# A change to a kernel

A Trainium2 kernel in Tile. Each change is traced through the code before it is run; then its result is given, and at the end why.

## The inputs

From the reference program:

~~~python
D_MODEL = 1024
BATCH = 1
SEQ = 512
DEPTH = 2
N_A_LAYERS = DEPTH // 2
N_B_LAYERS = DEPTH - N_A_LAYERS
D_FF = 4 * D_MODEL
NORM_EPS = 1e-6
NEG = -1e30
DIFF_HEAD_DIM = 64
DIFF_HEADS = D_MODEL // (2 * DIFF_HEAD_DIM)
Q_BLOCK = 128
REL_BUCKETS = 32
REL_MAX_DIST = 128
REL_HEADS = 2 * DIFF_HEADS
NSA_HEAD_DIM = 64
NSA_HEADS = D_MODEL // NSA_HEAD_DIM
NSA_KV_HEADS = 4
NSA_GROUP = NSA_HEADS // NSA_KV_HEADS
CMP_LEN = 32
CMP_STRIDE = 16
CMP_HIDDEN = 256
SLC_LEN = 64
SLC_TOPK = 16
SLC_FORCED_LOCAL = 2
FORCE_BONUS = 1e4
WINDOW = 512
NSA_Q_BLOCK = 32
NSA_IN_COLS = NSA_HEADS * NSA_HEAD_DIM + 3 * NSA_HEADS
KV_COLS = 6 * NSA_KV_HEADS * NSA_HEAD_DIM
N_A = DEPTH // 2
N_B = DEPTH - N_A
PLE_DIM = 256
EPS = 1e-6
ROPE_THETA = 10000.0
A_HEADS = 4
A_DQK = 128
A_DV = 256
A_QK = A_HEADS * A_DQK
A_VW = A_HEADS * A_DV
A_CONV = 4
A_CHUNK = 64
A_COLS = 2 * A_QK + 3 * A_VW + 2 * A_HEADS
B_KV_HEADS = 4
B_HD = 128
DILATED_GROUPS = ((128, 1), (512, 4), (2048, 16))
def setup_inputs(seed=0):
    out = dict(first_inputs(seed))
    for name, value in second_inputs(seed + 1).items():
        if name != "x":
            out[name + "_2"] = value
    return out
def setup_inputs(seed=0):
    import zlib
    import numpy as np
    out = dict(_drawn_inputs(seed))
    spreads = {}
    factors = {'attn_norm': 5.327,
     'mlp_norm': 2.79,
     'a_subln': 6.844,
     'kv_ada_b': 6.995,
     'kv_norm': 8.0,
     'cmp_pos': 4.37,
     'final_norm': 2.691,
     'norm_kv_2': 4.522,
     'knorm_2': 8.0,
     'norm_b_2': 4.578,
     'qnorm_b_2': 8.0,
     'ple_norm_2': 5.075}
    for name, (base, spread) in spreads.items():
        noise = np.random.default_rng([zlib.crc32(name.encode()), seed]).standard_normal(out[name].shape)
        drawn = base * np.exp(spread * noise) if base else spread * noise
        out[name] = __import__('jax').numpy.asarray(drawn.astype(out[name].dtype))
    for name, factor in factors.items():
        out[name] = (out[name] * factor).astype(out[name].dtype)
    return out
~~~

## The kernel

This version passes the check below. Parts that the changes do not touch are left out, as marked.

~~~python
import math
from contextlib import ExitStack
import concourse.bass as bass
import concourse.tile as tile
from concourse import mybir
from concourse._compat import with_exitstack
import concourse._compat as _compat
def _warn_once_fixed(msg, *args, **kwargs):
    kwargs.pop("level", None)
    pass
_compat.warn_once_per_call_stack = _warn_once_fixed
_compat.log.warn_once_per_call_stack = _warn_once_fixed
# ... lines 13 to 17 left out
FT = mybir.dt.float32
FR = mybir.dt.float32r
AF = mybir.ActivationFunctionType
OP = mybir.AluOpType
AX = mybir.AxisListType
PS = bass.MemoryType.PSUM
D = 1024
T = 512
NEG = -1e30
EPS = 1e-6
# ... lines 28 to 39 stand in the diff
PIPE_C = ((0, 0, 1, 2), (2, 0, 1, 3))
GELU_A = 0.044715
GELU_B = 2.0 * math.sqrt(2.0 / math.pi)
@with_exitstack
def net_kernel(ctx, tc, A, out, dbg=None):
    nc = tc.nc
    act, dve, pe, pool = nc.scalar, nc.vector, nc.tensor, nc.gpsimd
    D_, A_, P_ = dve, act, pool
# ... lines 48 to 51 left out
    SE_B = [P_, P_, P_, P_, P_, P_, P_, P_]
    def ctile(p, shape, name, dt=FT, tag=None, bufs=None):
        return p.tile(shape, dt, name=name, tag=tag or name, bufs=bufs)
    cst = ctx.enter_context(tc.tile_pool(name="cst", bufs=1))
    xpool = ctx.enter_context(tc.tile_pool(name="xpool", bufs=1))
    wpool = ctx.enter_context(tc.tile_pool(name="wpool", bufs=5))
    work = ctx.enter_context(tc.tile_pool(name="work", bufs=10))
    tiny = ctx.enter_context(tc.tile_pool(name="tiny", bufs=24))
    psum = ctx.enter_context(tc.tile_pool(name="psum", bufs=1, space=PS))
    dram = ctx.enter_context(tc.tile_pool(name="dram", bufs=1, space=bass.MemoryType.DRAM))
    def wk():
        return work.tile([128, 512], FT, name="wk", tag="wk", bufs=10)
    def tn(n=1):
        return tiny.tile([128, n], FT, name="tn", tag="tn%d" % n, bufs=24 if n == 1 else 2 if n == 32 else 4)
    PB = {"m0": 1, "m1": 1, "s": 2, "tp": 3, "o": 1}
    RING = {"mm": ["m0", "m1"], "s": ["s"], "tp": ["tp"], "o": ["o"]}
    turn = {}
    def pt(tag):
        ring = RING[tag]
        i = turn.get(tag, 0)
        turn[tag] = i + 1
        t = ring[i % len(ring)]
        return psum.tile([128, 512], FT, name=tag, tag=t, bufs=PB[t])
    def rings(**kw):
        RING.update({k: v.split() for k, v in kw.items()})
# ... lines 77 to 81 left out
    ident = ctile(cst, [128, 128], "ident")
    nc.sync.dma_start(ident, A["k_ident"])
    onesR = ctile(cst, [128, 128], "onesR", FR)
# ... lines 85 to 87 left out
    ones = onesR.bitcast(FT)
    eps = ctile(cst, [128, 1], "eps")
    dve.memset(eps, EPS)
    one1 = ctile(cst, [128, 1], "one1")
    dve.memset(one1, 1.0)
    at = {}
# ... lines 94 to 99 left out
        at[nme] = (i, r)
        return r + n
    def stage(st):
        t = [st.tile([128, 128], FT, name="stg%d" % i, tag="stg%d" % i, bufs=1) for i in range(3)]
        for i in (0, 2):
            pool.memset(t[i], 0.0)
        def first():
# ... lines 107 to 115 left out
    vec = ctile(cst, [128, 3, 128], "vec")
# ... lines 117 to 120 left out
    def V(nme, i=0, n=8):
        a, b = at[nme]
        return vec[:, a, b + i * n:b + i * n + n]
    cact = ctile(cst, [128, 8], "cact")
# ... lines 125 to 132 left out
    act.activation(ce, ce, AF.Exp, scale=-1.0)
# ... lines 134 to 138 left out
        return wpool.tile([128, 2048], FT, name="raw", tag="raw", bufs=2)
    class Stream:
        LA = 4
        eng = dve
        def __init__(self):
            self.src, self.ready, self.cur, self.nprep = [], [], 0, 0
        def add(self, nk, ncols, mode, dmas):
            self.src.append((nk, ncols, mode, dmas, self.eng))
        def prep_next(self):
# ... lines 148 to 150 left out
            rv = raw[:, :nk * ncols].rearrange("p (k c) -> p k c", k=nk)
# ... lines 152 to 163 left out
                h = wpool.tile([128, 1024], FR, name="wh", tag="wh", bufs=5)
                l = wpool.tile([128, 1024], FR, name="wl", tag="wl", bufs=5)
# ... lines 166 to 171 left out
        def prefetch(self):
            while len(self.ready) < self.cur + self.LA and self.nprep < len(self.src):
                self.prep_next()
        def get(self, n):
            while len(self.ready) < min(self.cur + n, 10 ** 9):
                self.prep_next()
            got = self.ready[self.cur:self.cur + n]
            self.cur += n
            return got
    W = Stream()
    def wsrc(w, nk=8):
        return w.rearrange("(k p) c -> p k c", p=128)
    def add_block(w, c0, ncols=256, mode="col", nk=8, k0=0):
# ... lines 185 to 197 left out
        for c0 in range(0, 1024, n):
# ... lines 199 to 215 left out
    for hp in range(4):
# ... lines 217 to 219 left out
    W.eng = WE_AO
    add_out(A["a_w_out"][0])
    W.eng = dve
# ... lines 223 to 232 left out
    W.eng = WE_B
# ... lines 234 to 237 left out
    W.eng = WE_BO
    add_out(A["b_w_out"][0])
    W.eng = dve
# ... lines 241 to 259 left out
    W.eng = WE_C
# ... lines 261 to 263 left out
    W.eng = WE_CO
    add_out(A["w_out_b_2"][0], 3, 1)
    W.eng = WE_E
# ... lines 267 to 269 left out
    def mm3(ps, quads, start=True, stop=True, late=False):
        seq = [(q[0], q[2]) for q in quads]
        for a, b in ((1, 2), (0, 3)) if late else ((0, 3), (1, 2)):
            seq += [(q[a], q[b]) for q in quads]
        for i, (s, m) in enumerate(seq):
            pe.matmul(ps, s, m, start=start and i == 0, stop=stop and i == len(seq) - 1)
    def split(H, L, src):
        act.activation(H, src, AF.Copy)
        dve.tensor_sub(L, src, H.bitcast(FT))
    def ftile(w, hH, hL, t0, t1, evac, nk=8):
        wh, wl = w
        ps = pt("mm")
        mm3(ps[:, :t1 - t0], [(wh[:, k, :], wl[:, k, :], hH[:, k, t0:t1], hL[:, k, t0:t1]) for k in range(nk)],
            late=LT)
        evac(ps[:, :t1 - t0], t0, t1)
# ... lines 285 to 290 left out
        for ps, ev in zip(pp, evacs):
            ev(ps, 0, T)
    def vtile(ws, hH, hL, tb, evac):
        ps = pt("mm")
        t0, t1 = tb * 128, tb * 128 + 128
        quads = []
        for k in range(8):
            wh, wl = ws[k // 4]
# ... lines 299 to 301 left out
    def warm(n):
        ps = pt("o")
        for i in range(n):
            pe.matmul(ps, onesR, onesR.unsqueeze(1).to_broadcast([128, 4, 128]), start=True, stop=True)
    def out_proj(hH, hL, evac, evac_last, na=NA, nb=8 - NA):
# ... lines 307 to 313 left out
        for a, b in ((0, 256), (256, 512)):
            for ct in range(8):
                wh, wl = ws[ct * 128 // n]
                c0 = ct * 128 % n
# ... lines 318 to 320 left out
    hH = ctile(cst, [128, 8, 512], "hH", FR)
    hL = ctile(cst, [128, 8, 512], "hL", FR)
    X = {}
    def x_new():
        X["t"] = xpool.tile([128, 8, 512], FT, name="x", tag="x", bufs=1)
        return X["t"]
    xs = dram.tile([128, 8, 512], FT, name="xs", tag="xs")
    class Norm:
        def __init__(self, g=None):
            self.acc, self.R, self.g = None, None, g
            self.got = [False, False]
        def add(self, ct, t0, t1):
            src = X["t"][:, ct, t0:t1]
            i = 0 if t0 == 0 else 1
            kw = {} if self.g is None else {"scale": self.g[:, ct:ct + 1]}
            if self.acc is None:
                self.R = self.acc = work.tile([128, 512], FT, name="accn", tag="accn", bufs=2)
            if not self.got[i]:
                act.activation(self.acc[:, t0:t1], src, AF.Square, **kw)
                self.got[i] = True
                if t1 == T:
                    self.got[1] = True
            else:
                sq = wk()
                act.activation(sq[:, :t1 - t0], src, AF.Square, **kw)
                NE.tensor_add(self.acc[:, t0:t1], self.acc[:, t0:t1], sq[:, :t1 - t0])
        def total(self, t0, t1):
            ps = pt("s")[:, :t1 - t0]
            pe.matmul(ps, ones, self.acc[:, t0:t1], start=True, stop=True)
            return ps
        def fin(self, t0, t1):
            rsq(self.R[:, t0:t1], self.total(t0, t1), 1.0 / D)
        def apply(self, G, sh, t0, t1, dH=None, dL=None):
            for c in range(8):
# ... lines 355 to 359 left out
                else:
                    dve.scalar_tensor_tensor(t, x, G[:, c:c + 1], self.R[:, t0:t1], op0=OP.mult, op1=OP.mult)
                H, L = hH[:, c, t0:t1], hL[:, c, t0:t1]
                if sh is None:
                    split(H, L, t)
                else:
                    act.activation(H, t, AF.Identity, bias=sh[:, c:c + 1])
                    dve.scalar_tensor_tensor(L, t, sh[:, c:c + 1], H.bitcast(FT), op0=OP.add, op1=OP.subtract)
    def rsq(dst, src, scale):
        act.activation(dst, src, AF.Ln, scale=scale, bias=eps)
        act.activation(dst, dst, AF.Exp, scale=-0.5)
    def sigm(dst, src, keep=None):
        v = dst if keep is None else keep
        dve.tensor_scalar(v, src, -80.0, None, op0=OP.max)
        act.activation(dst, v, AF.Exp, scale=-1.0)
        act.activation(dst, dst, AF.Ln, bias=one1)
        act.activation(dst, dst, AF.Exp, scale=-1.0)
    mod = ctile(cst, [128, 112], "mod")
    def ada_src(chunk):
        if chunk < 12:
            return A["ada_w"][chunk // 6], (chunk % 6) * 1024
        return A["kv_ada_w"], (chunk - 12) * 1024
    def ada_load(st, chunk, j, kh):
        w, c0 = ada_src(chunk)
        c0 += j * 512
        raw = st.tile([128, 2048], FT, name="ar", tag="ar", bufs={"st0": 5, "st1": 1}.get(st.name, 2))
        rv = raw.rearrange("p (k c) -> p k c", k=4)
        nc.sync.dma_start(rv, wsrc(w)[:, kh * 4:kh * 4 + 4, c0:c0 + 512])
        return rv
    def ada_mac(acc, rv, k, kk):
        if kk == 0:
# ... lines 391 to 415 stand in the diff
        acc, tr = wk(), wk()
        if j == 0:
            part[chunk] = tn(32)
        for kh in range(2):
            rv = ada_load(st, chunk, j, kh)
            for k in range(4):
                ada_mac(acc, rv, k, kh * 4 + k)
        dve.transpose(out=tr, in_=acc)
        dve.tensor_reduce(part[chunk][:, 16 * j:16 * j + 16], tr.rearrange("p (b r) -> p b r", r=32), AX.X, OP.add)
        if j == 1:
            waiting.append(chunk)
    def ada_end():
        while waiting:
            chunk = waiting.pop()
            ps = pt("tp")
            pe.matmul(ps[:, :32], rep32, part[chunk], start=True, stop=True)
            for m in range(4):
                r = slice(32 * m, 32 * m + 32)
                dve.tensor_add(mod[r, chunk * 8:chunk * 8 + 8], ps[r, m:32:4], vec[r, 1, chunk * 8:chunk * 8 + 8])
    class Ada:
        def __init__(self, chunks):
            self.left = [2 * c + j for c in chunks for j in range(2)]
        def some(self, st, n=1):
# ... lines 439 to 444 left out
    def M(chunk):
        return mod[:, chunk * 8:chunk * 8 + 8]
    def gain(nme, i, chunk):
        g = ctile(cst, [128, 8], "g_%s%d" % (nme, i))
        dve.scalar_tensor_tensor(g, M(chunk), 1.0, V(nme, i), op0=OP.add, op1=OP.mult)
        return g
    x = x_new()
    bias_r = dram.tile([16, 384], FT, name="bias_r", tag="bias_r")
    nlam = ctile(cst, [128, 1], "nlam")
    lam_init = 0.8 - 0.6 * math.exp(-0.3 * 0)
    with tc.tile_pool(name="st0", bufs=1) as st:
        xsrc = A["x"].rearrange("o (tb t) d -> t (o tb) d", t=128)
        ss = tn(4)
# ... lines 458 to 463 left out
        xins = [st.tile([128, 1024], FT, name="xin", tag="xin", bufs=4) for tb in range(4)]
        for tb, xin in enumerate(xins):
# ... lines 466 to 468 left out
            for hf in range(2):
                ps = pt("tp")
                for i in range(4):
                    c0 = (hf * 4 + i) * 128
                    pe.transpose(ps[:, i * 128:i * 128 + 128], xin[:, c0:c0 + 128], ident)
                xv, pv = x[:, hf * 4:hf * 4 + 4, tb * 128:tb * 128 + 128], ps.rearrange("p (a b) -> p a b", a=4)
                if hf < XE:
                    act.activation(xv, pv, AF.Copy)
# ... lines 477 to 482 left out
        ps = pt("s")
# ... lines 484 to 486 left out
        for tb, xin in enumerate(xins):
            act.activation(xin, xin, AF.Copy, scale=ss[:, tb:tb + 1])
        ts = []
        with tc.manual_schedule(engines={mybir.EngineType.DVE, mybir.EngineType.PE}):
            def xhat(c0, c1):
                for c in range(c0, c1):
                    ps = pt(("s", "mm")[c % 2])
                    for tb, xin in enumerate(xins):
# ... lines 495 to 522 stand in the diff
                                        ap=[[0, 128], [64, 4], [1, 64]]))
        lsc = wk()[:, :128].rearrange("p (a d) -> p a d", a=2)
        lv = lamb.rearrange("p (a b) d -> p a b d", b=2)
        dve.tensor_mul(lsc, lv[:, :, 0, :], lv[:, :, 1, :])
        ls = tn(2)
        dve.tensor_reduce(ls, lsc, AX.X, OP.add)
        act.activation(ls, ls, AF.Exp)
        dve.tensor_sub(nlam, ls[:, 1:2], ls[:, 0:1])
        dve.tensor_scalar(nlam, nlam, lam_init, None, op0=OP.subtract)
    def bias_tiles(st, c0, dst):
        n = dst.shape[1]
        pool.memset(dst[:, :, 256:512], 0.0)
        nc.sync.dma_start(dst[:, :, 0:256], bass.AP(tensor=bias_r.tensor, offset=bias_r.offset + c0 * 384,
# ... lines 536 to 538 left out
        for hf in range(2):
            nc.sync.dma_start(x[:, :, hf * 256:hf * 256 + 256], xs[:, :, hf * 256:hf * 256 + 256])
    def scaled(e, f0, f1=None, eng=None):
        if eng is act:
            if f1 is not None:
                dve.tensor_mul(f0, f0, f1)
            act.activation(e, e, AF.Copy, scale=f0)
# ... lines 546 to 552 stand in the diff
        a, b = probs
        if pr == 0:
            banks = [[(a, 0), (b, 0), (b, 1)]]
        else:
            banks = [[(a, 0), (b, 0), (a, 1), (b, 1)], [(a, 2), (b, 2), (b, 3)]]
        i0 = 0
        for bank in banks:
            ps = pt("tp")
# ... lines 561 to 567 stand in the diff
            i = 2 * kb
            j = min(i + 2, n)
            out.append((kb, (2 * pr + 2 - (j - i)) * 128, H[:, i:j, :].rearrange("p b c -> p (b c)"),
                        L[:, i:j, :].rearrange("p b c -> p (b c)")))
        return out
    def pv3(o, pr, movs, vH, vL, stop=True):
        seq = []
        for kb, c0, H, L in movs:
            d = o[:, c0:2 * pr * 128 + 256]
            seq += [(d, vH(kb), H), (d, vH(kb), L), (d, vL(kb), H)]
        for i, (d, s_, m_) in enumerate(seq):
            pe.matmul(d, s_, m_, start=i == 0, stop=i == len(seq) - 1)
    def at_tiles(st, bufs=1):
        return (st.tile([128, 13, 128], FR, name="atH", tag="atH", bufs=bufs),
# ... lines 582 to 591 stand in the diff
        return sb, sm
    class Pipe:
        def __init__(self, lag, order):
            self.q, self.lag, self.order = [], lag, order
        def put(self, *parts):
            self.q.append([0, None, parts])
            self.step()
        def step(self):
            for i in self.order:
                for e in self.q:
                    if e[0] == self.lag[i] and e[2] and len(e[2]) > i and e[2][i] is not None:
# ... lines 603 to 612 left out
    def boundary(n, fin, apply):
        if not n:
            return halves(lambda a, b: (fin(a, b), apply(a, b)))
        with tc.manual_schedule(engines={mybir.EngineType.PE}):
            fin(0, 256)
            apply(0, 256)
            warm(WB)
            fin(256, 512)
            warm(n)
            apply(256, 512)
    def resid(gt, nrm=None):
        def ev(ct, ps, t0, t1):
            xv = X["t"][:, ct, t0:t1]
            if gt is None:
                dve.tensor_add(xv, ps, xv)
            else:
                dve.scalar_tensor_tensor(xv, ps, gt[:, ct:ct + 1], xv, op0=OP.mult, op1=OP.add)
            if nrm is not None:
                nrm.add(ct, t0, t1)
        return ev
    def ple_in(st, l):
# ... lines 634 to 637 left out
        for k in range(2):
            ps = pt("tp")
            for tb in range(4):
                pe.transpose(ps[:, tb * 128:tb * 128 + 128], pin[:, tb, k * 128:k * 128 + 128], ident)
            split(pH[:, k, :], pL[:, k, :], ps)
        return pH, pL
    def ple(l, pH, pL, pw):
        for ch in range(2):
            (wh, wl), = W.get(1)
            W.prefetch()
            for j in range(4):
                c0 = j * 128
                ps = pt("mm")
                if l == 0:
                    mm3(ps, [(wh[:, k, c0:c0 + 128], wl[:, k, c0:c0 + 128], pH[:, k, :], pL[:, k, :])
                             for k in range(2)])
                    act.activation(pw[:, 4 * ch + j, :], ps, AF.Copy)
                else:
                    mm3(ps, [(pH[:, k, c0:c0 + 128], pL[:, k, c0:c0 + 128], wh[:, k, :], wl[:, k, :])
                             for k in range(2)])
                    act.activation(pw[:, j, ch * 512:ch * 512 + 512], ps, AF.Copy)
    with tc.tile_pool(name="st1", bufs=1) as st:
        vsc = ctile(st, [128, 1], "vsc")
# ... lines 661 to 667 stand in the diff
                qs = st.tile([128, 2, 512], FR, name="qs", tag="qs", bufs=2)
                def ev(ps, t0, t1, qs=qs):
                    for m in range(2):
                        a, b = (m * 64, m * 64 + 64), ((1 - m) * 64, (1 - m) * 64 + 64)
# ... lines 672 to 680 stand in the diff
                kh = st.tile([128, 2, 512], FR, name="kh", tag="kh", bufs=2)
                kl = st.tile([128, 2, 512], FR, name="kl", tag="kl", bufs=2)
                def ev(ps, t0, t1, kh=kh, kl=kl):
                    for m in range(2):
                        a, b = (m * 64, m * 64 + 64), ((1 - m) * 64, (1 - m) * 64 + 64)
                        act.activation(kh[a[0]:a[1], m, :], ps[a[0]:a[1], :], AF.Copy)
# ... lines 687 to 693 stand in the diff
            vv = st.tile([128, 4, 2, 256], FR, name="vv", tag="vv", bufs=2)
            for tb in range(4):
                vtile(wv, hH, hL, tb, lambda ps, tb: split(vv[:, tb, :, 0:128], vv[:, tb, :, 128:256],
                                                           ps.rearrange("p (a b) -> p a b", a=2)))
            R["v"] = vv
            return R
        def attn(h, R, direct):
            qs = R["q", h]
            kh, kl = R["k", h]
            vv = R["v"][:, :, h % 2, :]
            bt = st.tile([128, 2, 512], FT, name="bt", tag="bt", bufs=2)
            bias_tiles(st, 2 * h, bt)
            box = {}
            def front(pr):
                got = []
                for qb in (2 * pr, 2 * pr + 1):
                    w = 128 * qb + 128
                    q0 = qb * 128
                    ee = []
                    for m in range(2):
                        s = pt("s")
                        pe.matmul(s[:, :w], qs[:, m, q0:q0 + 128], kh[:, m, :w], start=True, stop=False)
                        pe.matmul(s[:, :w], qs[:, m, q0:q0 + 128], kl[:, m, :w], start=False, stop=True)
                        ee.append(softmax_exp(s[:, :w], bt[:, m, :w], w))
                    got.append(ee)
                return got
            def norm(got):
                probs = []
                s2 = tn(2)
                for i, ee in enumerate(got):
                    r1 = tn()
                    dve.reciprocal(r1, ee[1][1])
                    dve.scalar_tensor_tensor(r1, r1, nlam, ee[0][1], op0=OP.mult, op1=OP.mult)
                    dve.scalar_tensor_tensor(s2[:, i:i + 1], ee[0][1], EPS * 128, ee[0][1], op0=OP.mult, op1=OP.mult)
                    a = ee[1][0]
                    dve.scalar_tensor_tensor(a, a, r1, ee[0][0], op0=OP.mult, op1=OP.add)
                    probs.append(a)
                return probs, s2
            def trans(pr, got):
                return pair_T(st, pr, got[0]), got[1]
            def back(pr, got):
                movs, s2 = got
# ... lines 736 to 738 left out
                for kb, c0, H, L in movs:
                    i0 = c0 // 128 - 2 * pr
                    for i in range(i0, 2):
                        c = slice((i - i0) * 128, (i - i0) * 128 + 128)
                        seq += [(o3[:, i, :], H[:, c], vv[:, kb, :]), (o3[:, i, 0:128], L[:, c], vv[:, kb, 0:128])]
                for n, (dd, s_, m_) in enumerate(seq):
# ... lines 745 to 747 left out
                act.activation(lo, o3[:, :, 128:256], AF.Copy)
                dve.tensor_add(o, o3[:, :, 0:128], lo)
                ss = tn(2)
                for i in range(2):
                    act.activation(lo[:, i, :], o[:, i, :], AF.Square, accum_out=ss[:, i:i + 1])
                dve.tensor_add(ss, ss, s2)
                act.activation(ss, ss, AF.Ln, scale=1.0 / 128)
                act.activation(ss, ss, AF.Exp, scale=-0.5)
                for i in range(2):
                    act.activation(o[:, i, :], o[:, i, :], AF.Copy, scale=ss[:, i:i + 1])
                return o
            def fin(pr, o):
                ps = pt("tp")[:, :256]
                for i in range(2):
                    pe.transpose(ps[:, i * 128:i * 128 + 128], o[:, i, :], ident)
                cs = slice(pr * 256, pr * 256 + 256)
                if direct:
                    H, L = hH[:, h, cs], hL[:, h, cs]
                    act.activation(H, ps, AF.Copy, scale=vsc)
                    dve.scalar_tensor_tensor(L, ps, vsc, H.bitcast(FT), op0=OP.mult, op1=OP.subtract)
                else:
                    act.activation(y[:, h, cs], ps, AF.Copy, scale=vsc)
            for pr in range(2):
                pipe.put(lambda pr=pr: front(pr), norm, lambda p, pr=pr: trans(pr, p), lambda m, pr=pr: back(pr, m),
                         lambda o, pr=pr: fin(pr, o))
# ... lines 773 to 778 left out
        for hp in range(4):
# ... lines 780 to 796 left out
        if dbg is not None and name in dbg:
# ... lines 798 to 800 left out
    def mlp(l, nrm, nxt, g, sh, gt, later):
        boundary(WM[2], nrm.fin, lambda a, b: nrm.apply(g, sh, a, b))
        with tc.tile_pool(name="mlp%d" % l, bufs=1) as st:
# ... lines 804 to 830 left out
            def w2(c, last):
                def one(w, ct, t0, t1):
                    ps = pt("mm")
                    wh, wl = w
# ... lines 835 to 873 left out
    with tc.tile_pool(name="st2", bufs=1) as st:
# ... lines 875 to 879 left out
        gt = ctile(st, [128, 4, 16, 2], "gt")
        gc = ctile(st, [128, 16, 4], "gc")
        with tc.tile_pool(name="st2a", bufs=1) as s2:
# ... lines 883 to 890 left out
            def ev_raw(s, gp):
                def ev(ps, t0, t1):
                    for gi in range(2):
                        g = 2 * gp + gi
                        src = ps[gi * 64:gi * 64 + 64, :]
                        pv = pos[gi * 64:gi * 64 + 64, s, :]
                        for par in range(2):
                            sv = bass.AP(tensor=src.tensor, offset=src.offset + par,
                                         ap=[list(src.ap[0]), [2, 16], [16, 31]])
                            bv = pv[:, par:32:2].unsqueeze(2).to_broadcast([64, 16, 31])
                            dve.tensor_add(Fs[s][par * 64:par * 64 + 64, :, g, :], sv, bv)
                return ev
            def ev_k(b, gp):
                def ev(ps, t0, t1):
                    for gi in range(2):
                        g = 2 * gp + gi
                        a, d = (gi * 64, gi * 64 + 64), ((1 - gi) * 64, (1 - gi) * 64 + 64)
                        act.activation(KH[a[0]:a[1], g, b, :], ps[a[0]:a[1], :], AF.Copy)
                        dve.tensor_sub(KH[d[0]:d[1], g, b, :], ps[a[0]:a[1], :],
                                       KH[a[0]:a[1], g, b, :].bitcast(FT))
# ... lines 911 to 926 left out
            def fparts():
                return [s2.tile([128, 1024], FR, name=n, tag=n, bufs=1) for n in ("FH", "FL")]
            def hidden(s):
# ... lines 930 to 932 left out
                for hf in range(2):
                    W.prefetch()
                    ws = W.get(2)
                    FH, FL = [t[:, :992].rearrange("p (k c) -> p k c", k=8) for t in fparts()]
# ... lines 937 to 996 left out
            for th in range(2):
                for b in range(2):
                    for tb in (2 * th, 2 * th + 1):
                        def ev(ps, tb, b=b):
                            pv = ps.rearrange("p (g d) -> p g d", g=4)
                            split(VB[:, b, tb, :, 0:64], VB[:, b, tb, :, 64:128], pv)
# ... lines 1003 to 1008 left out
        with tc.tile_pool(name="st2b", bufs=1) as s2:
# ... lines 1010 to 1013 left out
            def qproj(g):
                R = {}
                ws = W.get(2)
                for i in range(2):
# ... lines 1018 to 1020 left out
                    def ev(ps, t0, t1, i=i):
                        for rr in range(2):
                            q = R[2 * i + rr]
                            a, b = (rr * 64, rr * 64 + 64), ((1 - rr) * 64, (1 - rr) * 64 + 64)
                            hi = rr
                            act.activation(q[a[0]:a[1], hi, :], ps[a[0]:a[1], :], AF.Copy, scale=0.125)
                            act.activation(q[b[0]:b[1], 1 - hi, :], ps[a[0]:a[1], :], AF.Copy, scale=0.125)
                            dve.scalar_tensor_tensor(q[b[0]:b[1], hi, :], ps[a[0]:a[1], :], 0.125,
                                                     q[a[0]:a[1], hi, :].bitcast(FT), op0=OP.mult, op1=OP.subtract)
                            dve.scalar_tensor_tensor(q[a[0]:a[1], 1 - hi, :], ps[a[0]:a[1], :], 0.125,
                                                     q[a[0]:a[1], hi, :].bitcast(FT), op0=OP.mult, op1=OP.subtract)
                    ftile(ws[i], hH, hL, 0, T, ev)
                return R
            def gates():
# ... lines 1035 to 1047 left out
                dve.tensor_scalar(gtf, gtf, 1.0, None, op0=OP.add)
                dve.reciprocal(gt, gtf.rearrange("p (a h b) -> p a h b", h=16, b=3)[:, :, :, 1:3])
# ... lines 1050 to 1058 left out
                act.activation(gcf, gcf, AF.Exp, scale=-1.0)
                dve.tensor_scalar(gcf, gcf, 1.0, None, op0=OP.add)
                dve.reciprocal(gcf, gcf)
            def cmp_probs(g, R):
# ... lines 1063 to 1071 left out
                mx = tn(16)
# ... lines 1073 to 1075 left out
                sm = tn(16)
                dve.tensor_reduce(sm, v3, AX.X, OP.add)
                dve.reciprocal(sm, sm)
                def fin():
                    dve.tensor_mul(sm, sm, gc[:, :, g])
                    dve.tensor_mul(sm[:, 0:1], sm[:, 0:1], rowv)
                    dve.tensor_mul(v3, v3, sm.unsqueeze(2).to_broadcast([128, 16, 32]))
                    dve.transpose(out=sk, in_=sb)
                    PC[g] = [s2.tile([128, 512], FR, name=n, tag=n, bufs=1) for n in ("pcH", "pcL")]
                    split(*PC[g], sk)
                return fin
            PC = {}
            def attn(g, rr, R, direct, mid):
                h = 4 * g + rr
                q = R[rr]
                bt = s2.tile([128, 1, 512], FT, name="bt", tag="bt", bufs=2)
                bias_tiles(s2, h, bt)
                st_ = {}
                def begin():
                    o = st_["o"] = pt("o")
                    r0 = rr * 32
                    for i, mv in enumerate(PC[g]):
                        pe.matmul(o, VC[r0:r0 + 32, g, :], mv[r0:r0 + 32, :], start=i == 0, stop=False,
                                  tile_position=(r0, 0))
                def end():
                    o = st_["o"]
                    t = wk()
                    act.activation(t[0:64], o[64:128, :], AF.Copy)
# ... lines 1104 to 1106 left out
                        if h % 2 == 0:
                            X["yt"] = wk()
                        dst = X["yt"][p0:p0 + 64, :]
                    else:
                        dst = y[p0:p0 + 64, j, :]
                    dve.tensor_add(dst, o[0:64, :], t[0:64])
                    if direct and h % 2 == 1:
# ... lines 1114 to 1133 stand in the diff
                        begin()
                    o = st_["o"]
                    for i, (kb, c0, H, L) in enumerate(movs):
                        last = b == 1 and pr == 1 and i == len(movs) - 1
                        for mv in (H, L):
                            pe.matmul(o[:, c0:2 * pr * 128 + 256], VB[:, b, kb, g, :], mv, start=False,
                                      stop=last and mv is L)
                    if b == 1 and pr == 1:
                        end()
# ... lines 1143 to 1149 stand in the diff
            rings()
            pipe = Pipe(*PIPE_B)
            for g in range(4):
                W.prefetch()
                mid = [cmp_probs(g, cur)]
                if g == 0:
                    mid.insert(0, gates)
# ... lines 1157 to 1162 left out
                if g == 2:
                    for j in range(6):
                        split(hH[:, j, :], hL[:, j, :], y[:, j, :])
                    x_back()
            rings(mm="m0 m1", o="o", s="s", tp="tp")
            nrm = Norm()
            out_proj(hH, hL, resid(M(8)), resid(M(8), nrm))
    if check("xa1"):
        return
    g_m1 = gain("mlp_norm", 1, 10)
    nf, nrm2 = Norm(), Norm(V("final_norm"))
    mlp(1, nrm, [nf, nrm2], g_m1, M(9), M(11), Ada(ADA1))
    if check("xm1"):
        return
    g_fa = ctile(cst, [128, 8], "g_fa")
    dve.tensor_mul(g_fa, V("final_norm"), V("norm_a_2"))
    def refin(a, b):
        r1, r2, sq = nf.R[:, a:b], nrm2.R[:, a:b], wk()[:, :b - a]
        act.activation(r1, nf.total(a, b), AF.Ln, scale=1.0 / D, bias=eps)
        s2 = nrm2.total(a, b)
        act.activation(sq, r1, AF.Exp, scale=-1.0)
        act.activation(r1, r1, AF.Exp, scale=-0.5)
        dve.tensor_mul(sq, s2, sq)
        rsq(r2, sq, 1.0 / D)
        dve.tensor_mul(r2, r2, r1)
    boundary(WM[4], refin, lambda a, b: nrm2.apply(g_fa, None, a, b))
    with tc.tile_pool(name="st3", bufs=1) as st:
# ... lines 1190 to 1205 left out
        def gates():
            (gwh, gwl), = W.get(1)
            W.prefetch()
            ps = pt("mm")
            mm3(ps[:64], [(gwh[:, k, :], gwl[:, k, :], hH[:, k, :], hL[:, k, :]) for k in range(8)])
            def r4(nm):
                return wk()[0:4]
            f4, ip, t4, lf = r4("f4"), r4("ip"), r4("t4"), r4("lf")
            act.activation(f4, ps[32:36, :], AF.Copy)
# ... lines 1215 to 1235 left out
            c0, c1 = r4("c0"), r4("c1")
# ... lines 1237 to 1251 left out
        def proj(hd):
            R = {}
            ws = W.get(2)
            evs = []
            for i, nme in enumerate("qk"):
                W.prefetch()
                H = st.tile([128, 512], FR, name=nme + "H", tag=nme + "H", bufs=2)
                L = st.tile([128, 512], FR, name=nme + "L", tag=nme + "L", bufs=2)
                R[nme] = (H, L)
                def ev(ps, t0, t1, H=H, L=L, i=i):
                    cv = st.tile([128, 516], FT, name="cv", tag="cv", bufs=2)
                    ct = hd + 4 * i
                    wv = lambda j: V("conv_a_2", j)[:, ct:ct + 1]
                    dve.memset(cv[:, 0:3], 0.0)
                    act.activation(cv[:, 3:515], ps, AF.Copy)
                    t = wk()
                    dve.tensor_scalar(t, cv[:, 0:512], wv(0), None, op0=OP.mult)
                    for j in range(1, 4):
                        dve.scalar_tensor_tensor(t, cv[:, j:j + 512], wv(j), t, op0=OP.mult, op1=OP.add)
                    sg = wk()
                    sigm(sg, t, t)
                    dve.scalar_tensor_tensor(sg, t, kscale if i else 1.0, sg, op0=OP.mult, op1=OP.mult)
                    split(H, L, sg)
# ... lines 1275 to 1294 left out
            for i in range(2):
                W.prefetch()
                def ev(ps, t0, t1, i=i):
                    t = wk()
                    sigm(sz[:, i, :], ps, t)
                    dve.tensor_mul(sz[:, i, :], sz[:, i, :], t)
# ... lines 1301 to 1384 left out
    with tc.tile_pool(name="st4", bufs=1) as st:
# ... lines 1386 to 1389 left out
        def ev(ct, ps, t0, t1):
            g = wk()[:, :t1 - t0]
            sigm(g, ps)
            dve.tensor_mul(g, g, pw[:, ct, t0:t1])
            xv = X["t"][:, ct, t0:t1]
            dve.tensor_add(xv, xv, g)
            nb.add(ct, t0, t1)
# ... lines 1397 to 1410 left out
    with tc.tile_pool(name="st5", bufs=1) as st:
# ... lines 1412 to 1423 left out
        def rope_ev(H, L, g):
            def ev(ps, t0, t1):
                sq = wk()
                act.activation(sq, ps, AF.Square)
                ss = pt("s")
                pe.matmul(ss, ones, sq, start=True, stop=True)
                Rr = wk()
                rsq(Rr, ss, 1.0 / 128)
                kn = wk()
                dve.scalar_tensor_tensor(kn, ps, g, Rr, op0=OP.mult, op1=OP.mult)
                u = wk()
                dve.tensor_mul(u[64:128], kn[0:64], sinT[0:64])
                dve.tensor_mul(u[0:64], kn[64:128], sinT[64:128])
                dve.tensor_mul(kn, kn, cosT)
                dve.tensor_add(u, u, kn)
                split(H, L, u)
# ... lines 1440 to 1455 left out
        def proj(h):
            R = {}
# ... lines 1458 to 1464 left out
            def ev(ps, t0, t1):
                t = wk()
                sigm(R["z"], ps, t)
                dve.tensor_mul(R["z"], R["z"], t)
            ftile(ws[3], hH, hL, 0, T, ev)
            return R
        def attn(h, R, direct):
            box = {}
            def front(pr):
                got = []
                for qb in (2 * pr, 2 * pr + 1):
# ... lines 1476 to 1490 left out
                    nm = tn()
                    dve.tensor_reduce(nm, mx, AX.X, OP.min)
                    sm = tn(3)
# ... lines 1494 to 1498 left out
            def norm(got):
                probs = []
# ... lines 1501 to 1510 left out
            def back(pr, movs):
                if pr == 0:
                    box["o"] = pt("o")
                o = box["o"]
                pv3(o, pr, movs, lambda kb: vH[:, kb, h * 128:h * 128 + 128],
                    lambda kb: vL[:, kb, h * 128:h * 128 + 128])
                if pr == 0:
                    return
                dst = wk() if direct else y[:, h, :]
                dve.tensor_mul(dst, o, R["z"])
                if direct:
                    split(hH[:, h, :], hL[:, h, :], dst)
# ... lines 1523 to 1542 left out
    with tc.tile_pool(name="st6", bufs=1) as st:
# ... lines 1544 to 1553 left out
        for grp in range(2):
            ws = [W.get(2), W.get(2)]
            for th in range(2):
                for b in range(2):
                    for tb in (2 * th, 2 * th + 1):
                        c0 = grp * 512 + b * 256
                        def ev(ps, tb, c0=c0):
                            g = wk()[:, :256]
                            sigm(g, ps)
                            dve.tensor_mul(g, g, pw[:, tb, c0:c0 + 256])
                            dve.tensor_add(g, g, xt[:, tb, c0:c0 + 256])
                            nc.sync.dma_start(out[0, tb * 128:tb * 128 + 128, c0:c0 + 256], g)
# ... lines 1566 to 1609 left out
def kernel(**inputs):
# ... lines 1611 to 1623 left out
    for i, (shape, dtype) in enumerate(_OUTS):
        dt = _mybir.dt.from_np(_np.dtype(dtype))
        outs.append(nc.dram_tensor(f"out_{i}_dram", shape, dt, kind="ExternalOutput").ap())
# ... lines 1627 to 1630 left out
~~~

## The check

Each version is built for the chip and then run in the instruction-level simulator with its race detector on. The run must end, and the outputs must be finite and agree with the reference within bounds. A version can fail by a data race, a semaphore race, a deadlock, NaN or inf, wrong values, a read of memory that it has not written, or a refusal by the build. The simulator fills memory that was never written with NaN and refuses most reads of bytes that still belong to an earlier tile. Tile gives a tile its slot at its first write; tiles of one tag take their slots in the order in which the code first writes them, while other ready work may be reordered; a deadlock over slots is found when the kernel is built.

## Change 1, to the kernel above

~~~diff
--- before.py
+++ after.py
@@ -28,12 +28,13 @@
 NA = 4
 VT = 0
 ML = (1,)
-WM = [2, 7, 4, 0, 0, 0]
+WM = [4, 7, 4, 0, 0, 0]
 WB = 4
-N0, N1, XC, XE = 6, 6, 4, 1
+N0, N1, N2, N3, XE = 6, 6, 6, 6, 1
 LT = False
 LV = True
 NP = (3, 6)
+PT = ((0, 0),)
 ADA0, ADA1 = [5, 13, 12, 7, 6, 8, 10, 9], [11]
 PIPE_A = ((0, 1, 2, 3, 4), (1, 3, 2, 0, 4))
 PIPE_B = ((0, 1, 3, 4), (1, 2, 0, 3))
@@ -391,25 +392,30 @@
             dve.tensor_scalar(acc, rv[:, k, :], cact[:, 0:1], None, op0=OP.mult)
         else:
             dve.scalar_tensor_tensor(acc, rv[:, k, :], cact[:, kk:kk + 1], acc, op0=OP.mult, op1=OP.add)
-    def ada_first(st, chunk, j, n):
-        acc = wk()
-        rv = [ada_load(st, chunk, j, kh) for kh in range(2)]
-        for kk in range(n):
-            ada_mac(acc, rv[kk // 4], kk % 4, kk)
-        ps = pt("tp")
-        for i in range(4):
-            for kk in range(n, 8):
-                pe.matmul(ps[:, i:i + 1], rv[kk // 4][:, kk % 4, i * 128:i * 128 + 128], cact[:, kk:kk + 1],
-                          start=kk == n, stop=kk == 7)
-        if chunk == 0:
-            warm(WM[j])
-        for i in range(4):
-            pe.matmul(ps[:, 4 + i:5 + i], acc[:, i * 128:i * 128 + 128], ones[:, 0:1], start=True, stop=True)
-        m = mod[:, chunk * 8 + j * 4:chunk * 8 + j * 4 + 4]
-        def fin():
-            dve.tensor_add(m, ps[:, 0:4], vec[:, 1, chunk * 8 + j * 4:chunk * 8 + j * 4 + 4])
-            dve.tensor_add(m, ps[:, 4:8], m)
-        return fin
+    class Gemv:
+        def __init__(self, st, chunk, j):
+            self.i0 = chunk * 8 + j * 4
+            self.rv = [ada_load(st, chunk, j, kh) for kh in range(2)]
+            self.acc = None
+        def mac(self, k0, k1):
+            if k0 == 0:
+                self.acc = wk()
+            for kk in range(k0, k1):
+                ada_mac(self.acc, self.rv[kk // 4], kk % 4, kk)
+        def mul(self, n):
+            self.n, self.ps = n, pt("tp")
+            for i in range(4):
+                for kk in range(n, 8):
+                    pe.matmul(self.ps[:, i:i + 1], self.rv[kk // 4][:, kk % 4, i * 128:i * 128 + 128],
+                              cact[:, kk:kk + 1], start=kk == n, stop=kk == 7)
+        def red(self):
+            for i in range(4):
+                pe.matmul(self.ps[:, 4 + i:5 + i], self.acc[:, i * 128:i * 128 + 128], ones[:, 0:1],
+                          start=True, stop=True)
+        def fin(self):
+            m = mod[:, self.i0:self.i0 + 4]
+            dve.tensor_add(m, self.ps[:, 0:4], vec[:, 1, self.i0:self.i0 + 4])
+            dve.tensor_add(m, self.ps[:, 4:8], m)
     part, waiting = {}, []
     def ada(st, half):
         chunk, j = divmod(half, 2)
@@ -495,28 +501,64 @@
                         pe.transpose(ps[:, tb * 128:tb * 128 + 128], xin[:, c * 128:c * 128 + 128], ident)
                     ts.append(wk())
                     act.activation(ts[c], ps, AF.Copy)
-            a = ada_first(st, 1, 0, 6)
-            xhat(0, XC)
-            b = ada_first(st, 1, 1, 6)
-            xhat(XC, 8)
-            a()
-            b()
-            g0 = gain("attn_norm", 0, 1)
-            for c in range(8):
-                act.activation(ts[c], ts[c], AF.Copy, scale=g0[:, c:c + 1])
-            a = ada_first(st, 0, 0, N0)
-            b = ada_first(st, 0, 1, N1)
+            def scale(c0, c1):
+                dve.scalar_tensor_tensor(g0[:, c0:c1], M(1)[:, c0:c1], 1.0, V("attn_norm", 0)[:, c0:c1],
+                                         op0=OP.add, op1=OP.mult)
+                for c in range(c0, c1):
+                    act.activation(ts[c], ts[c], AF.Copy, scale=g0[:, c:c + 1])
+            def shift(c0, c1):
+                for c in range(c0, c1):
+                    H, L, sh = hH[:, c, :], hL[:, c, :], M(0)[:, c:c + 1]
+                    act.activation(H, ts[c], AF.Identity, bias=sh)
+                    dve.scalar_tensor_tensor(L, ts[c], sh, H.bitcast(FT), op0=OP.add, op1=OP.subtract)
+            def products(i, c0, c1, **k):
+                wh, wl = first_w[i]
+                mm3(first[i], [(wh[:, c, :], wl[:, c, :], hH[:, c, :], hL[:, c, :]) for c in range(c0, c1)], **k)
+            g0 = ctile(cst, [128, 8], "g0")
+            a1 = Gemv(st, 1, 0)
             W.prep_next()
+            a0 = Gemv(st, 0, 0)
+            a1.mac(0, N1)
+            a1.mul(N1)
+            xhat(0, 4)
+            a1.red()
+            a0.mac(0, 2)
+            a1.fin()
+            scale(0, 4)
+            a0.mac(2, N0)
+            a0.mul(N0)
+            xhat(4, 8)
+            warm(WM[0])
+            a0.red()
+            a0.fin()
+            shift(0, 4)
+            first = [pt("mm"), pt("mm"), pt("s"), pt("s")]
+            first_w = W.get(2)
+            W.prep_next()
+            b1 = Gemv(st, 1, 1)
+            b0 = Gemv(st, 0, 1)
             nc.sync.dma_start(bias_r, brow)
-            for c in range(8):
-                if c % 4 == 0:
-                    (b if c else a)()
-                H, L, sh = hH[:, c, :], hL[:, c, :], M(0)[:, c:c + 1]
-                act.activation(H, ts[c], AF.Identity, bias=sh)
-                dve.scalar_tensor_tensor(L, ts[c], sh, H.bitcast(FT), op0=OP.add, op1=OP.subtract)
+            first_w = first_w + W.get(2)
+            for i in range(2):
+                products(i, 0, 4, stop=False)
+            b1.mac(0, N3)
+            products(2, 0, 4, stop=False)
+            b1.mul(N3)
+            b1.red()
+            b0.mac(0, 2)
+            b1.fin()
+            scale(4, 8)
+            products(3, 0, 4, stop=False)
+            b0.mac(2, N2)
+            b0.mul(N2)
+            warm(WM[1])
+            b0.red()
+            b0.fin()
+            shift(4, 8)
+            for i in range(4):
+                products(i, 4, 8, start=False)
             for i, s_ in ((0, stA), (2, stC)):
                 vec_T(i, s_)
-            W.prefetch()
     def lam():
         lamb = wk()[:, :256].rearrange("p (a d) -> p a d", a=4)
         nc.sync.dma_start(lamb, bass.AP(tensor=A["a_lambda"].tensor, offset=A["a_lambda"].offset,
@@ -546,7 +588,7 @@
         else:
             (eng or pool).tensor_scalar(e, e, f0, f1, op0=OP.mult, **({} if f1 is None else {"op1": OP.mult}))
         return e
-    def pair_T(st, pr, probs):
+    def pair_T(st, pr, probs, nsa=False):
         n = (3, 7)[pr]
         H = st.tile([128, n, 128], FR, name="aH%d" % pr, tag="aH%d" % pr, bufs=2 - pr)
         L = st.tile([128, n, 128], FR, name="aL%d" % pr, tag="aL%d" % pr, bufs=2 - pr)
@@ -561,7 +603,14 @@
             for i, (e, kb) in enumerate(bank):
                 pe.transpose(ps[:, i * 128:i * 128 + 128], e[:, kb * 128:kb * 128 + 128], ident)
             m = len(bank)
-            split(H[:, i0:i0 + m, :], L[:, i0:i0 + m, :], ps[:, :m * 128].rearrange("p (b c) -> p b c", c=128))
+            p3 = ps[:, :m * 128].rearrange("p (b c) -> p b c", c=128)
+            if nsa and (pr, i0) in PT:
+                f = wk()[:, :m * 128].rearrange("p (b c) -> p b c", c=128)
+                act.activation(f, p3, AF.Copy)
+                act.activation(H[:, i0:i0 + m, :], p3, AF.Copy)
+                pool.tensor_sub(L[:, i0:i0 + m, :], f, H[:, i0:i0 + m, :].bitcast(FT))
+            else:
+                split(H[:, i0:i0 + m, :], L[:, i0:i0 + m, :], p3)
             i0 += m
         out = []
         for kb in range(2 * pr + 2):
@@ -582,10 +631,11 @@
                 st.tile([128, 13, 128], FR, name="atL", tag="atL", bufs=bufs))
     def at_mov(t, kb):
         return t[:, 4 * kb:3 * kb + 4, :].rearrange("p b c -> p (b c)")
-    def softmax_exp(s_ps, bias, w):
+    def softmax_exp(s_ps, bias, w, sm=None):
         bias = bass.AP(tensor=bias.tensor, offset=bias.offset + w - 1, ap=[list(bias.ap[0]), [-1, w]])
         sb = wk()[:, :w]
-        nm, sm = tn(), tn()
+        nm = tn()
+        sm = tn() if sm is None else sm
         dve.tensor_tensor_reduce(out=sb, in0=s_ps, in1=bias, scale=-1.0, scalar=3e38, op0=OP.add, op1=OP.min,
                                  accum_out=nm)
         act.activation(sb, sb, AF.Exp, scale=-1.0, bias=nm, accum_out=sm)
@@ -661,7 +711,7 @@
         dve.tensor_scalar(vsc, V("a_subln", 0, 1), 1.0 - lam_init, None, op0=OP.mult)
         def qkv(hp):
             R = {}
-            wq = W.get(2)
+            wq = first_w[:2] if hp == 0 else W.get(2)
             for i in range(2):
                 W.prefetch()
                 h = 2 * hp + i
@@ -672,9 +722,9 @@
                         act.activation(qs[a[0]:a[1], m, :], ps[a[0]:a[1], :], AF.Copy, scale=0.125)
                         dve.scalar_tensor_tensor(qs[b[0]:b[1], m, :], ps[a[0]:a[1], :], 0.125,
                                                  qs[a[0]:a[1], m, :].bitcast(FT), op0=OP.mult, op1=OP.subtract)
-                ftile(wq[i], hH, hL, 0, T, ev)
+                ftile(wq[i], hH, hL, 0, T, ev) if hp else ev(first[i], 0, T)
                 R["q", h] = qs
-            wkk = W.get(2)
+            wkk = first_w[2:] if hp == 0 else W.get(2)
             for i in range(2):
                 W.prefetch()
                 h = 2 * hp + i
@@ -687,7 +737,7 @@
                         act.activation(kh[b[0]:b[1], m, :], ps[a[0]:a[1], :], AF.Copy)
                         for d in (a, b):
                             dve.tensor_sub(kl[d[0]:d[1], m, :], ps[a[0]:a[1], :], kh[a[0]:a[1], m, :].bitcast(FT))
-                ftile(wkk[i], hH, hL, 0, T, ev)
+                ftile(wkk[i], hH, hL, 0, T, ev) if hp else ev(first[2 + i], 0, T)
                 R["k", h] = (kh, kl)
             wv = W.get(2)
             W.prefetch()
@@ -1114,20 +1164,21 @@
                         split(hH[:, j, :], hL[:, j, :], X["yt"])
                 def front(b, pr):
                     got = []
+                    sm = tn(2)
                     for qb in (2 * pr, 2 * pr + 1):
                         w = 128 * qb + 128
                         q0 = qb * 128
                         s = pt("s")
                         for i in range(2):
                             pe.matmul(s[:, :w], q[:, i, q0:q0 + 128], KH[:, g, b, :w], start=i == 0, stop=i == 1)
-                        got.append((qb,) + softmax_exp(s[:, :w], bt[:, 0, :w], w))
-                    return got
+                        got.append((qb, softmax_exp(s[:, :w], bt[:, 0, :w], w, sm[:, qb % 2:qb % 2 + 1])[0]))
+                    return got, sm
                 def norm(b, got):
                     probs = []
-                    for qb, e, sm in got:
-                        cf = tn()
-                        dve.reciprocal(cf, sm)
-                        probs.append(scaled(e, cf, gt[:, qb, h, b:b + 1], SE_B[qb + 4 * b]))
+                    got, sm = got
+                    dve.reciprocal(sm, sm)
+                    for i, (qb, e) in enumerate(got):
+                        probs.append(scaled(e, sm[:, i:i + 1], gt[:, qb, h, b:b + 1], SE_B[qb + 4 * b]))
                     return probs
                 def back(b, pr, movs):
                     if b == 0 and pr == 0:
@@ -1143,7 +1194,7 @@
                 for b in range(2):
                     for pr in range(2):
                         pipe.put(lambda b=b, pr=pr: front(b, pr), lambda e, b=b: norm(b, e),
-                                 lambda p, pr=pr: pair_T(s2, pr, p), lambda m, b=b, pr=pr: back(b, pr, m))
+                                 lambda p, pr=pr: pair_T(s2, pr, p, True), lambda m, b=b, pr=pr: back(b, pr, m))
                         while mid:
                             mid.pop(0)()
             cur = qproj(0)
~~~

### Trace

1. Hunks in order.
   - Constants: `WM[0]` goes 2 to 4, `XC` gives way to `N2, N3`, and `PT = ((0, 0),)` is new.
   - `ada_first` becomes class `Gemv`, using tags `wk`, `ar` and `tp`, and writing `mod`.
   - The st0 body is reordered. Four PSUM tiles `first` (m0, m1, two of `s`) are held into st1, and weights `first_w` are taken early. The trailing `W.prefetch()` is removed.
   - `pair_T` gains an `nsa` path with a `wk` tile and a `pool.tensor_sub`.
   - `softmax_exp` gains `sm`.
   - `qkv` uses `first` and `first_w` for hp 0.
   - The NSA `front` and `norm` share a `tn(2)`, and the last hunk passes `True` to `pair_T`.

2. Does `Gemv` write the right columns of `mod` before they are read? `i0 = chunk * 8 + j * 4`: a1 gives 8..11, a0 gives 0..3, b1 gives 12..15, b0 gives 4..7. `scale(0, 4)` reads `M(1)[:, 0:4]`, columns 8..11, after `a1.fin()`. `shift(0, 4)` reads 0..3 after `a0.fin()`. `scale(4, 8)` follows `b1.fin()` and `shift(4, 8)` follows `b0.fin()`. `g0` is written in two halves, each before its use as scale. `V("attn_norm", 0)` was already read before `vec_T(0)` and `vec_T(2)`, and still is. All four producers precede their readers.

3. Gemv's PSUM. `mul(6)` does kk 6 and 7 for columns 0..3, each with `start=kk == n`, one column finishing before the next begins. The Trainium skill's PSUM page says a first_mm clears the bank's bits, not its data. Finished columns therefore survive the later starts, and `red` with `start=True` on columns 4..7 overwrites only those. `acc` covers kk 0..5, so the sum covers all 8. `fin` adds both parts, each instruction with one PSUM operand. Sound.

4. Do the split groups of `products` accumulate? `products(i, 0, 4, stop=False)` starts with `start=True` on its first matmul only. `products(i, 4, 8, start=False)` has `start and i == 0` false throughout. Per the same page, another first_mm in the same bank between the two would lose the sum. The matmuls printed between them are b1 and b0 (`tp`) and `warm` (`o`). `PB` gives m0 1, m1 1, s 2, tp 3, o 1: eight banks, so the four `first` tiles sit in banks of their own. With all 8 c and the four product terms of each quad, the sums equal those of `ftile`.

5. Can the held banks block the fixed PE order? `xhat` takes `s` for even c and `mm` for odd. Its four `mm` turns are m0, m1, m0, m1, so `first` gets m0, m1, then two `s`. Each xhat tile is freed by its ACT copy to `ts[c]`, earlier in the code. After `first`, only `vec_T` and unprinted lines before `qkv(0)` could ask for `s` or `mm`. The body of `vec_T` is left out, so its tag cannot be read. The printed lines show no such request before `ev(first[i], 0, T)`.

6. `tp` has 3 slots: a1, a0, b1 take them, and b0's needs a1's. `a1.fin()` is far earlier in the DVE order. The cross waits run as follows: DVE `a1.fin` waits for PE `a1.red`, which waits for `a1.mac`, earlier on DVE. `a0.red` waits for `a0.mac(2, 6)`, before `a0.fin`. `b1.red` waits for `b1.mac`, placed before `b0.mac(0, 2)`. `b0.red` waits for `b0.mac(2, 6)`. Every wait points to an earlier line, so no cycle closes.

7. `ar` has 5 slots in st0. a1 uses 2, a0 uses 2, b1's first half takes the fifth. b1's second half and b0's first half reuse a1's, freed after `a1.mac` and `a1.mul`; b0's second reuses one of a0's, freed after `a0.mac(2, N0)`. Both releases stand before the new loads.

8. `wk` has 10 slots. First writes run a1.acc, ts0..3, a0.acc, ts4..7. `a1.red()` has already released a1.acc, so at ts7 eight ts plus a0.acc are live: nine. Whether the unprinted `brow` is a `wk` cannot be seen; if so, ten, which still fits. b1.acc and b0.acc come after `a0.red` and `shift(0, 4)`, which free five.

9. Weights. `raw` is 2048 wide and `wh` is 1024, so with `ncols=256, nk=8` one prep appears to yield two entries; the lines that decide are left out. On either reading, `W.get(2)` prepares what is missing, and four of five `wh` slots are held. Is the order right? The earlier `qkv(0)` took q with its first `get(2)` and k with the second; `first_w[:2]` and `first_w[2:]` match, as do `first[i]` and `first[2 + i]`. In st1, `W.prefetch()` with cur 4 asks for entries 5..8. Those slots are freed by products already issued in st0. The removed prefetch is replaced by these calls, and `get` never depends on it.

10. The evacuators get `first[i]` instead of `ps[:, :512]`. They index `ps[a[0]:a[1], :]`, valid on the tile, and the widths agree at 512. The two conditional expressions call either `ftile` or `ev`, never both.

11. `pair_T` with `nsa`: pr 0, i0 0, m = 3, so 384 columns of `f`. `act` reads `p3` twice; `pool.tensor_sub` reads `f` and `H`, both in SBUF, and writes `L` in SBUF. GpSimd may not touch PSUM, and no operand here is there. `L = f - H` equals the old split. pr 1 has (1, 0) and (1, 4), neither in `PT`. Pool writing a float32r tile: the Trainium skill does not forbid it in the GPSIMD page's rules, and the dtype sits in memory as 4 bytes. No printed line rejects it.

12. Does `f` exhaust `wk`? PIPE_B lags are 0, 1, 3, 4 with order norm, trans, front, back. At a trans, items t-1, t-2, t-3 hold six tiles, plus `f` makes seven. At `back`, six plus the `t` of `end` already made seven. So the code-order peak is unchanged, and `f` is released by the subtraction.

13. Shared `sm`: qb = 2pr and 2pr+1 give columns 0 and 1, both written by `accum_out` before `dve.reciprocal(sm, sm)`. `norm` uses `sm[:, i:i + 1]` with the same i. `SE_B` is all pool, so `f0` is not altered. `tn2` has 4 slots; norm runs before front in each step, so one is live at a time here. `front` returns a pair and `norm` unpacks it; the A pipe passes pairs likewise.

14. Weighing. No printed line leads to a fault. The riskiest access is the sums in m0, m1 and `s`, half-finished within pool st0 and then held into st1; it is closed by `start=False` in `products(i, 4, 8, ...)` and by `ev(first[i], 0, T)` before any printed new request for those tags. The residue is `vec_T`'s unseen tag and unprinted prep details. The forecast is that the version will pass.

Verdict before the run: it passes the check (chance of passing: 81 in 100).

### Result

The version passed the check.

## Why change 1 passed

A near version deadlocked:

~~~text
DeadlockException: Deadlock detected!
Tile wh_378 (needed by I-380, InstActivation from kernel.py::170) is waiting for a slot of tag 'wh' (without tag= or offset=, a tile's tag is its name) of pool 'wpool' (bufs=5); all of that tag's slots are held by wh_220, wh_224, wh_356, wh_360, wh_374.
Tile mm_608 (needed by I-609, InstMatmult from kernel.py::276) is waiting for a slot of tag 'm0' of pool 'psum' (bufs=1); all of that tag's slots are held by mm_350.
Tile mm_635 (needed by I-636, InstMatmult from kernel.py::276) is waiting for a slot of tag 'm1' of pool 'psum' (bufs=1); all of that tag's slots are held by mm_351.
[cut]
~~~

From that version to this one:

~~~diff
--- before.py
+++ after.py
@@ -538,5 +538,4 @@
             b1 = Gemv(st, 1, 1)
             b0 = Gemv(st, 0, 1)
-            W.prep_next()
             nc.sync.dma_start(bias_r, brow)
             first_w = first_w + W.get(2)
~~~

The tightest place is tag `wh` of `wpool`, `bufs=5`. `first_w` keeps its weights from the first `W.get(2)` until `products(i, 4, 8, start=False)`. Two `W.prep_next()` calls, one after `a1 = Gemv(st, 1, 0)` and one after `first_w = W.get(2)`, fill four slots, so the second `W.get(2)` has nothing to prepare. No third preparation stands before the last products.

The near version has that third `W.prep_next()`, after `b0 = Gemv(st, 0, 1)`. Its message lists five holders: wh_220, wh_224, wh_356, wh_360 and wh_374. By order these are the two pairs of `first_w` and the first tile of a third pair; wh_378 is the sixth. The first four are freed only by the last products.

Those need `b1` and `b0`, whose `mac` work is on DVE, in fixed order under `manual_schedule`. Likely the third pair's DVE split stands before `b1.mac(0, N3)` and blocks it; the message does not name that link, and part of `prep_next` is left out. mm_608 and mm_635, waiting on mm_350 and mm_351, follow: the `first` tiles were never evacuated.

The deciding rule, five slots each held until its last reader, comes from the code and the message. That deadlock is found at build, so nothing reaches a chip.

The trace in hindsight. The forecast was right. Step 9 decided it with "four of five `wh` slots are held", but left the tiles per preparation open on unprinted lines; the near run's ids fit two, so the second `get(2)` prepares nothing. Step 14 ranked the PSUM sums as riskiest instead.

Step 4 is false in one number: `mm3` makes three product terms of each quad, (0, 2), (0, 3) and (1, 2), not four. Its list of the matmuls between the halves also omits the `products` calls on the other `first` tiles, which sit in other banks. The accumulation still holds.

Step 12 miscounts: "six plus the `t` of `end` already made seven" omits `X["yt"] = wk()`. With it live the printed tiles count eight at `back`, and eight at a trans with `f`, so its conclusion of an unchanged peak still holds for them; both stay below ten, though `wk` tiles on unprinted lines cannot be counted.

Steps 5 and 8 left the tag of `vec_T` and the tile behind `brow` open, and step 11 the float32r write on Pool; the pass settles them for this build and simulator only.

To carry over. When weights are taken early and kept until late matmuls in a fixed engine order, count the tiles every preparation before those matmuls makes against the tag's `bufs`; one preparation too many can block the work that frees the slots.
